# A change to a kernel

A Trainium2 kernel in raw Bass. Each change is traced through the code before it is run; then its result is given, and at the end why.

## The inputs

From the reference program:

~~~python
D_MODEL = 1024
BATCH = 1
SEQ = 512
DEPTH = 2
GRID_W = 64
CTX_LEN = 256
HEAD_DIM = 64
ROPE_BASE = 10000.0
NORM_EPS = 1e-6
BLOCK = 128
A_HEADS = 8
A_KV_HEADS = 2
A_GROUP = A_HEADS // A_KV_HEADS
A_WINDOW = 128
A_WIDTH = A_HEADS * HEAD_DIM
A_KV_WIDTH = A_KV_HEADS * HEAD_DIM
B_INNER = D_MODEL
B_HEAD_DIM = 64
B_HEADS = B_INNER // B_HEAD_DIM
B_GROUPS = 2
B_HPG = B_HEADS // B_GROUPS
B_STATE = 128
B_CONV = 5
B_CHUNK = 128
B_XBC = B_INNER + 2 * B_GROUPS * B_STATE
C_HEADS = D_MODEL // (2 * HEAD_DIM)
C_VDIM = 2 * HEAD_DIM
C_WIDTH = C_HEADS * C_VDIM
EVEN_SPLITS = (A_WIDTH, A_KV_WIDTH, A_KV_WIDTH, A_WIDTH, B_INNER, B_XBC, 2 * B_HEADS)
EVEN_IN = A_WIDTH + A_KV_WIDTH + A_KV_WIDTH + A_WIDTH + B_INNER + B_XBC + 2 * B_HEADS
EVEN_MIX = A_WIDTH + B_INNER
ODD_IN = 4 * C_WIDTH
N_EVEN = (DEPTH + 1) // 2
N_ODD = DEPTH // 2
kernel_name = 'hybrid_swa_ssd_diffattn_prefix_trunk'
~~~

The reference program's inputs, by name, type and shape:

~~~text
x: float32 [1, 512, 1024]
c: float32 [1, 1024]
ctx: float32 [1, 256, 1024]
c_ctx: float32 [1024]
mod_w: float32 [2, 1024, 3072]
mod_b: float32 [2, 3072]
norm_w: float32 [2, 1024]
ev_w_in: float32 [1, 1024, 3872]
ev_w_out: float32 [1, 1536, 1024]
ev_q_norm: float32 [1, 64]
ev_k_norm: float32 [1, 64]
ev_sink: float32 [1, 8]
ev_conv_w: float32 [1, 5, 1536]
ev_conv_b: float32 [1, 1536]
ev_dt_bias: float32 [1, 2, 16]
ev_a_log: float32 [1, 2, 16]
ev_d_skip: float32 [1, 16]
ev_ssm_norm: float32 [1, 1024]
od_w_in: float32 [1, 1024, 4096]
od_w_out: float32 [1, 1024, 1024]
od_q_norm: float32 [1, 64]
od_k_norm: float32 [1, 64]
od_lambda: float32 [1, 4, 64]
od_head_norm: float32 [1, 128]
~~~

## The kernel

This version passes the check below. Parts that the changes do not touch are left out, as marked.

~~~python
from contextlib import ExitStack
import math
import numpy as np
import concourse.bass as bass
from concourse import mybir
P = 128
D = 1024
KD = D // P
SEQ, CTX = 512, 256
NX, NC = SEQ // P, CTX // P
NT = NX + NC
TOK = SEQ + CTX
HD = 64
SLAB = 512
# ... lines 15 to 20 left out
A_W = A_HEADS * HD
# ... lines 22 to 36 left out
C_HEADS, C_V = 8, 128
LAMBDA_INIT = 0.8 - 0.6 * math.exp(-0.3)
SCALE = HD ** -0.5
# ... lines 40 to 47 left out
ROW_TAP, ROW_CONVB, ROW_SSM, ROW_HEAD = 0, TAPS * FT, TAPS * FT + FT, TAPS * FT + FT + KD
ROWS2 = ROW_HEAD + 1
SEGS = (("x", 0, SEQ, NX), ("c", SEQ, CTX, NC))
Z_PARTS = 4
def stages_layer0():
    st = [("params", 0), ("params", 1)]
# ... lines 54 to 66 left out
    fill = [("ga", f, s) for f in range(4) for s in range(2)]
# ... lines 68 to 88 left out
    fill = [("z", t, n) for n in range(2) for t in range(NT)]
# ... lines 90 to 96 left out
    fill = [part for z in fill for part in [("zpart",) + z[1:] + (j,) for j in range(Z_PARTS - 1)] + [z]]
# ... lines 98 to 100 left out
    for n in range(len(heads) + 3):
# ... lines 102 to 113 left out
        if not fill and after_z:
            st.append(after_z.pop(0))
            if after_z and after_z[0][0] in ("ytr", "ynorm"):
                st.append(after_z.pop(0))
    st += after_z + [("gatesum", 0)]
    st += [("out0", 0, t) for t in range(NT)]
    for t in range(NT):
        st += [("out0", 1, t)]
        if t < NT - 1:
            st += [("norm", 1, t)]
    return st
# ... lines 125 to 161 stand in the diff
def count_stages():
    seen, out = {}, {}
    for s in STAGES:
        seen[s[0]] = seen.get(s[0], 0) + 1
        out[s] = seen[s[0]]
    return out, seen
AT, TOTAL = count_stages()
assert len(AT) == len(STAGES)
# ... lines 170 to 176 stand in the diff
    kind = stage[0]
    if kind == "mod":
        return [stage]
    if kind == "xbc":
        return [("xbc", stage[1] // 4)]
    if kind in ("kvdt", "q", "ga"):
        return [(kind,)]
    if kind == "z":
        return [("z", stage[2])]
    if kind == "out0":
# ... lines 187 to 192 stand in the diff
    for _k in slabs_of(_s):
        if _k not in LAST_USE:
            SLABS.append(_k)
# ... lines 196 to 206 left out
FIRST_STEP = ((1, NT - 1), (0, NX))
# ... lines 208 to 219 left out
SC1 = ordinal(("sc1",))
HEADU = ordinal(("q", "k1", "q1"))
HEADN = {s: n - NT for s, n in HEADU.items()}
# ... lines 223 to 246 left out
def build(nc, ins, out):
# ... lines 248 to 252 left out
    with ExitStack() as ctx:
        def sb(name, width, dt=F32):
            return ctx.enter_context(nc.sbuf_tensor(name, [P, width], dt))[:, :]
        def sem(name):
            return ctx.enter_context(nc.semaphore(name))
        ps = ctx.enter_context(nc.psum_tensor("ps", [P, 8, 512], F32))[:, :, :]
        ring = sb("ring", RING * KD * SLAB)
        hT = sb("hT", KD * TOK).rearrange("p (k t) -> p k t", k=KD)
        xs_all = sb("xs_all", NT * D)
# ... lines 262 to 264 left out
        def carve(start, width):
            assert start + width <= POOL, (start, width)
            return pool_mem[:, start:start + width]
        consts = sb("consts", 5 * P)
        ones = sb("ones", P)
# ... lines 270 to 285 left out
        stat = sb("stat", 192)
        ident, le, ge, gt, lt = (consts[:, n * P:(n + 1) * P] for n in range(5))
# ... lines 288 to 315 left out
        qk_sq = carve(S0 + 1280, 640)
        rope_a, rope_b = carve(S0 + 1920, 640), carve(S0 + 2560, 640)
        rope_t = carve(S0 + 3200, 1024).rearrange("p (w a t d) -> p w a t d", w=2, a=2, t=NX)
        rope_raw = carve(3072, 512).rearrange("p (a t d) -> p a t d", a=2, t=NX)
# ... lines 320 to 322 left out
        gate_thz = carve(3584, 2 * 512).rearrange("p (r n) -> p r n", r=2)
        y_junk = carve(3584, D)
# ... lines 325 to 344 stand in the diff
        xs = xin
        x1 = xin
# ... lines 347 to 349 left out
        junk = hT.rearrange("p k t -> p (k t)")[:, 0:D]
        junk1 = carve(7680, D)
# ... lines 352 to 358 left out
        nmax, esink = stat[:, 148:156], stat[:, 156:164]
# ... lines 360 to 362 left out
        head_gain = stat[:, 184:185]
        neg_lam = stat[:, 185:186]
        slab_in = [sem(f"slab_in{n}") for n in range(RING)]
        unit_ready = sem("unit_ready")
        unit_done = [sem(f"unit_done{n}") for n in range(2)]
        const_in, row_in, bc_in, lam_in, rope_in, rope1_in = (sem(n) for n in (
            "const_in", "row_in", "bc_in", "lam_in", "rope_in", "rope1_in"))
        x_in_s = [sem(f"x_in{t}") for t in range(NT)]
        xres_in, gate_in, gate1_in = sem("xres_in"), sem("gate_in"), sem("gate1_in")
        mod_stored, mod_rows = sem("mod_stored"), sem("mod_rows")
        out_stored = sem("out_stored")
        edges_ready, tanh_c, silu_c_ready, cols_ready = (sem(n) for n in (
            "edges_ready", "tanh_c", "silu_c_ready", "cols_ready"))
        sq_ready, rstd_ready, xhat_ready = sem("sq_ready"), sem("rstd_ready"), sem("xhat_ready")
        conv_tanh, silu_ready, tr_ready, tr_done = (sem(n) for n in (
            "conv_tanh", "silu_ready", "tr_ready", "tr_done"))
        dt_exp, dt_dve, dta_ready = sem("dt_exp"), sem("dt_dve"), sem("dta_ready")
        xdt_ready, xw_ready, tri_ready = sem("xdt_ready"), sem("xw_ready"), sem("tri_ready")
        seg_ready, emat_ready, intra_ready = sem("seg_ready"), sem("emat_ready"), sem("intra_ready")
        seg_done = [sem(f"seg_done{n}") for n in range(2)]
        st_ready, st_done, h_ready, intra_done = (sem(n) for n in ("st_ready", "st_done", "h_ready", "intra_done"))
        trn_ready, trn_done = sem("trn_ready"), [sem(f"trn_done{n}") for n in range(2)]
        gate_tanh, head_sq, head_ss, head_rstd, qk_ready = (sem(n) for n in (
            "gate_tanh", "head_sq", "head_ss", "head_rstd", "qk_ready"))
        score_ready, nmax_ready, prob_ready, probn_ready, pt_ready, pt_done = (sem(n) for n in (
            "score_ready", "nmax_ready", "prob_ready", "probn_ready", "pt_ready", "pt_done"))
        gated_y, y_sq, y_rstd, y_ready, x1_ready = (sem(n) for n in (
            "gated_y", "y_sq", "y_rstd", "y_ready", "x1_ready"))
        gates_ready, pads_ready = sem("gates_ready"), sem("pads_ready")
        o_sq, o_rstd, o_ready, o_gated = sem("o_sq"), sem("o_rstd"), sem("o_ready"), sem("o_gated")
# ... lines 393 to 399 stand in the diff
            n = [0]
            def link(instr):
# ... lines 402 to 405 left out
        def wait_unit(eng, stage):
            eng.wait_ge(unit_ready, UNIT[stage] + 1)
        def wait_done(eng, stage):
            n = UNIT[stage]
            eng.wait_ge(unit_done[n % 2], n // 2 + 1)
        def wait_done_upto(eng, stage):
            n = UNIT[stage]
            for m in (n - 1, n):
                eng.wait_ge(unit_done[m % 2], m // 2 + 1)
        def bank_of(stage):
            return ps[:, UNIT[stage] % 2, :]
        def done_sem(stage):
            return unit_done[UNIT[stage] % 2]
        def pair(n):
            b = 2 + 2 * (n % 2)
            return ps[:, b:b + 2, :].rearrange("p b n -> p (b n)")
        pt_bank = ps[:, 6:8, :].rearrange("p b n -> p (b n)")
# ... lines 423 to 429 left out
        def slab_source(key):
# ... lines 431 to 446 left out
            first = {"q1": 0, "k1": D, "v1": 2 * D, "g1": 3 * D}[kind] + key[1] * SLAB
# ... lines 448 to 452 left out
        def _(sp):
# ... lines 454 to 493 left out
        def _(pe):
# ... lines 495 to 503 left out
            def slabs(stage):
                return [slab_landing(key) for key in slabs_of(stage)]
            def project(stage, width, lhs_of, rhs_of, count):
                bank = begin(stage)
                for k in range(count):
                    mm = pe.matmul(bank[:, 0:width], lhs_of(k), rhs_of(k), start=(k == 0), stop=(k == count - 1))
                mm.then_inc(unit_ready, 1)
            def token_major(stage, t, width=SLAB):
                (w,) = slabs(stage)
                project(stage, width, lambda k: hT[:, k, t * P:(t + 1) * P], lambda k: w[:, k, 0:width], KD)
# ... lines 514 to 518 left out
            def turn(stage, blocks):
                bank = begin(stage)
                for j, b in enumerate(blocks):
                    mm = pe.transpose(bank[:, j * P:(j + 1) * P], b, ident)
                mm.then_inc(unit_ready, 1)
# ... lines 524 to 526 left out
            for stage in STAGES:
# ... lines 528 to 664 left out
                elif kind in ("z", "zpart"):
                    t, unit = a[0], ("z",) + a[:2]
                    parted = ("zpart",) + a[:2] + (0,) in AT
                    part = (a[2] if kind == "zpart" else Z_PARTS - 1) if parted else 0
# ... lines 669 to 671 left out
                    for k in range(part * step, (part + 1) * step):
                        mm = pe.matmul(bank, hT[:, k, t * P:(t + 1) * P], w[:, k, :], start=(k == 0),
# ... lines 674 to 676 left out
                elif kind == "score":
# ... lines 678 to 684 left out
                    lhs, tiles = qT[:, i, t * P:(t + 1) * P], local_tiles(t)
                    bank = pair(n)
                    first = 512 - len(tiles) * P
# ... lines 688 to 697 left out
                elif kind == "ptr":
# ... lines 699 to 704 left out
                    for j in range(nb):
                        mm = pe.transpose(pt_bank[:, j * P:(j + 1) * P], prob[:, n % 2, (6 - nb + j) * P:(7 - nb + j) * P],
                                          ident)
                    mm.then_inc(pt_ready, 1)
                elif kind == "pv":
                    t, g = a
                    pe.wait_ge(pt_done, SCORE[("score", t, g, A_GROUP - 1)] + 1)
                    tiles = local_tiles(t) + [NX, NX + 1]
                    bank = begin(stage)
                    for j, kt in enumerate(tiles):
                        mm = pe.matmul(bank, vdup[:, kt, g, :, :], probT[:, j, :, :], start=(j == 0),
                                       stop=(j == len(tiles) - 1))
                    mm.then_inc(unit_ready, 1)
                elif kind == "ytr":
                    k, s = a
                    _, first, _, tiles = SEGS[s]
                    pe.wait_ge(y_ready, at("ynorm", first // P + tiles - 1))
                    turn(stage, [yacc[:, first // P + j, k * P:(k + 1) * P] for j in range(tiles)])
                elif kind == "out0":
# ... lines 724 to 727 left out
                    for k in range(KM):
                        if k % 6 == 0:
                            slab = slab_landing(("out0", n, k // 6))
                        src = gaT[:, k, :] if k < 4 else hT[:, k - 4, :]
                        mm = pe.matmul(bank, src[:, t * P:(t + 1) * P], slab[:, k % 6, :], start=(k == 0),
                                       stop=(k == KM - 1))
                    mm.then_inc(unit_ready, 1)
                elif kind in ("k1", "v1", "q1", "g1"):
                    if stage == ("k1", 0, 0):
                        wait_hT(1)
                    token_major(stage, a[1])
# ... lines 739 to 764 stand in the diff
                        pe.wait_ge(pt_done, len(SCORE))
                    else:
# ... lines 767 to 773 stand in the diff
                    pe.wait_ge(pt1_done, at(*stage))
                    if stage == ("pv1", 0, 0):
                        wait_done_upto(pe, ("v1", 1, NT - 1))
                    bank = begin(stage)
                    for j in range(NT):
                        mm = pe.matmul(bank[:, 0:P], probT1[:, j, :], v1v[:, j, h * P:(h + 1) * P],
                                       start=(j == 0), stop=(j == NT - 1))
                    mm.then_inc(unit_ready, 1)
# ... lines 782 to 791 stand in the diff
            V = nc.vector
            def ropes(src, groups, wtab, wrow, token_tile, ta, tb):
                v = src.rearrange("p (h d) -> p h d", d=HD)
                a = ta[:, 0:groups * HD].rearrange("p (h d) -> p h d", d=HD)
                if token_tile >= NX:
                    link(V.tensor_tensor(a, v, wrow.unsqueeze(1).to_broadcast([P, groups, HD]), ALU.mult))
                    return
                cos = wtab[:, 0, token_tile, :].unsqueeze(1).to_broadcast([P, groups, HD])
# ... lines 800 to 829 left out
            for stage in STAGES:
                kind, a = stage[0], stage[1:]
                if kind == "params":
                    wait_unit(dve, stage)
                    dst, count = ((vec1, ROWS1), (vec2, ROWS2))[a[0]]
# ... lines 835 to 972 left out
                elif kind == "state":
                    d, c = a
                    if stage + (0,) in STATEU:
                        first = a in FIRST_STEP
# ... lines 977 to 980 left out
                        for g in range(B_G):
                            n = STATEU[stage + (g,)]
                            dve.wait_ge(st_ready, n + 1)
                            part, src = hst[:, g * 512:(g + 1) * 512], ps[:, (4, 7)[n % 2], :]
                            if first:
                                V.tensor_copy(part, src).then_inc(st_done, 1)
                            else:
                                V.tensor_tensor(part, part, src, ALU.add).then_inc(st_done, 1)
                        dve.wait_ge(st_done, n + 1)
                        V.tensor_copy(stat[:, 186:187], ones[:, 0:1]).then_inc(h_ready, 1)
                elif kind == "ysum":
# ... lines 992 to 994 left out
                    part = yacc[:, c, g * 512:(g + 1) * 512]
                    if (d, c) in FIRST_STEP:
                        dve.wait_ge(xdt_ready, step + 1)
                        V.tensor_tensor(part, part, ps[:, 5 + g, :], ALU.add).then_inc(intra_done, 1)
                    else:
# ... lines 1000 to 1003 left out
                        link(V.tensor_tensor(part, part, y_in[:, g, :], ALU.add))
                elif kind == "ga":
                    f, s = a
                    _, first, count, _ = SEGS[s]
                    n = GATE[stage]
                    dve.wait_ge(gate_tanh, n + 1)
# ... lines 1010 to 1016 stand in the diff
                    if n == 0:
                        dve.wait_ge(rope_in, 16)
                        gain_tables(rope_t, rope_raw, qkw[:, 0:64], qkw[:, 64:128])
                        V.memset(kpad[HD:P, 0, :], 0.0)
                        V.memset(kpad[0:HD, 1, :], 0.0).then_inc(pads_ready, 1)
                    if stage == ("k1", 0, 0):
# ... lines 1023 to 1035 stand in the diff
                    V.tensor_reduce(ss_h[:, 0:groups], sq.rearrange("p (h d) -> p h d", d=HD), AXX, ALU.add
                                    ).then_inc(head_ss, 1)
                    if kind == "q":
                        buf, ta = qk[:, t % 2, :], rope_a
                        ropes(buf[:, 0:A_W], 8, rope_t[:, 0], qkw[:, 0:64], t, rope_a, rope_b)
# ... lines 1041 to 1047 stand in the diff
                    dve.wait_ge(head_rstd, n + 1)
                    if kind == "q":
                        for g in range(A_KV):
                            V.tensor_tensor(
                                buf[:, 0:A_W].rearrange("p (i g d) -> p g i d", g=A_KV, d=HD)[:, g, :, :],
                                ta[:, g * 256:(g + 1) * 256].rearrange("p (i d) -> p i d", d=HD),
                                rs_h[:, 4 * g:4 * g + 4].unsqueeze(2).to_broadcast([P, A_GROUP, HD]), ALU.mult)
                        buf, ta, first, groups = buf[:, A_W:640], ta[:, A_W:640], 8, 2
                    else:
                        first = 0
                    V.tensor_tensor(buf.rearrange("p (h d) -> p h d", d=HD),
                                    ta[:, 0:groups * HD].rearrange("p (h d) -> p h d", d=HD),
                                    rs_h[:, first:first + groups].unsqueeze(2).to_broadcast([P, groups, HD]), ALU.mult
                                    ).then_inc(qk_ready, 1)
                elif kind in ("score", "sc1"):
                    if kind == "score":
# ... lines 1064 to 1066 left out
                        first = 512 - len(local_tiles(t)) * P
# ... lines 1068 to 1079 left out
                elif kind == "pnorm":
                    t, g, i = a
                    n = SCORE[("score",) + a]
                    r, first = n % 8, 512 - len(local_tiles(t)) * P
# ... lines 1084 to 1097 left out
                elif kind == "z":
# ... lines 1099 to 1101 left out
                    V.scalar_tensor_tensor(out=zg, in0=gate_thz[:, n % 2, :], scalar=1.0, in1=bank_of(stage),
                                           op0=ALU.add, op1=ALU.mult).then_inc(done_sem(stage), 1)
                    wait_done(dve, stage)
                    part = yacc[:, t, n_ * SLAB:(n_ + 1) * SLAB]
                    V.tensor_tensor(part, part, zg, ALU.mult).then_inc(gated_y, 1)
# ... lines 1107 to 1111 left out
                elif kind == "ytr":
                    k, s = a
                    if s == 0:
                        wait_unit(dve, stage)
                        V.tensor_scalar(hT[:, k, 0:SEQ], bank_of(stage), vec2[:, ROW_SSM + k:ROW_SSM + k + 1], None,
                                        ALU.mult).then_inc(done_sem(stage), 1)
                elif kind == "gatesum":
                    layer = a[0]
                    if layer == 0:
                        dve.wait_ge(gate_in, 16 * 3)
                        link(V.tensor_tensor(gate_bc, gate_bc, gate_b.unsqueeze(1).to_broadcast([P, 2, D]), ALU.add))
# ... lines 1123 to 1131 stand in the diff
                    if kind == "out0":
# ... lines 1133 to 1144 stand in the diff
                    dve.wait_ge(gate_tanh, n + 1)
                    V.scalar_tensor_tensor(out=g1v[:, t, n_ * SLAB:(n_ + 1) * SLAB], in0=gate_th1, scalar=1.0,
                                           in1=bank_of(stage), op0=ALU.add, op1=ALU.mult
                                           ).then_inc(done_sem(stage), 1)
                elif kind == "comb1":
                    h, t = a
                    n = at(*stage) - 1
                    if n == 0:
                        dve.wait_ge(lam_exp, 1)
                        link(V.tensor_tensor(neg_lam, lam_e[:, 3:4], lam_e[:, 2:3], ALU.subtract))
                        link(V.tensor_scalar(neg_lam, neg_lam, -LAMBDA_INIT, None, ALU.add))
                    dve.wait_ge(prob1_ready, 2 * n + 2)
                    r = (2 * n) % 8
# ... lines 1158 to 1164 stand in the diff
                    h, t = a
                    dve.wait_ge(o_sq, at(*stage))
                    if h % 4 == 0:
                        wait_done(dve, ("g1", h // 4, t))
                    part = g1v[:, t, h * P:(h + 1) * P]
                    r = 2 * (at(*stage) - 1) % 8
                    V.scalar_tensor_tensor(out=part, in0=bank_of(stage)[:, 0:P], scalar=rinv[:, r:r + 1], in1=part,
                                           op0=ALU.mult, op1=ALU.mult).then_inc(done_sem(stage), 1)
                elif kind == "hnorm":
                    h = a[0]
                    dve.wait_ge(o_rstd, h + 1)
                    for tile in range(NX):
                        wait_done(dve, ("pv1", h, tile))
                    g3 = g1v[:, :, h * P:(h + 1) * P]
                    V.tensor_tensor(g3, g3, rs_o[:, h * NX:(h + 1) * NX].unsqueeze(2).to_broadcast([P, NX, P]),
                                    ALU.mult).then_inc(o_ready, 1)
                elif kind == "otr":
# ... lines 1182 to 1188 stand in the diff
            link = chained(act, act_chain)
            A = nc.scalar
            act.dma_start(slab_ap(SLABS[0]), slab_source(SLABS[0])).then_inc(slab_in[0], 16)
            for stage in STAGES:
                kind, a = stage[0], stage[1:]
                if kind == "params" and a[0] == 0:
                    wait_done(act, stage)
                    A.activation(silu_c, vec1[:, 0:16].rearrange("p (r k) -> p r k", r=2), ACT.Tanh, scale=0.5
                                 ).then_inc(tanh_c, 1)
                elif kind == "mod":
# ... lines 1199 to 1204 left out
                    A.copy(part_of(stage), bank_of(stage)).then_inc(done_sem(stage), 1)
# ... lines 1206 to 1231 left out
                elif kind == "trn":
                    layer, k, s = a
                    n = TRN[stage]
                    if n % 2 == 1:
                        _, first, count, _ = SEGS[s]
# ... lines 1237 to 1239 left out
                        for i in range(k, k + 1 + s):
                            last = A.activation(hT[:, i, first:first + count],
                                                bank[:, (i - k) * count:(i - k + 1) * count], ACT.Identity,
                                                scale=gain_cols[:, 8 * s + i:8 * s + i + 1],
                                                bias=mod_cols[:, 16 * s + i:16 * s + i + 1])
# ... lines 1245 to 1281 left out
                elif kind == "seg":
# ... lines 1283 to 1286 left out
                    A.activation(emat[:, n % 3, :], ps[:, 2 + u % 2, :], ACT.Exp).then_inc(seg_done[u % 2], 1)
                elif kind in ("ga", "z", "g1"):
                    n = GATE[stage]
                    count = SEGS[a[1]][2] if kind == "ga" else SLAB
                    wait_unit(act, stage)
                    dst = {"ga": gate_th[:, 0:count], "z": gate_thz[:, n % 2, :], "g1": gate_th1}[kind]
                    back = 2 if kind == "z" else 1
                    if n >= back:
                        wait_done_upto(act, GATES[n - back])
                    if n == 0:
                        act.wait_ge(silu_ready, at("silu", 7))
                    A.activation(dst, bank_of(stage)[:, 0:count], ACT.Tanh, scale=0.5).then_inc(gate_tanh, 1)
                elif kind in ("q", "k1", "q1"):
                    n = HEADU[stage]
                    t = a[-1]
                    wait_unit(act, stage)
                    if kind == "q":
                        if t >= 2:
                            act.wait_ge(tr_ready, TR[("qtr", t - 2)] + 1)
                        buf, sq = qk[:, t % 2, :], qk_sq
# ... lines 1307 to 1319 stand in the diff
                    if t == 0:
                        act.wait_ge(pads_ready, 1)
                    act.wait_ge(tr_ready, TR[stage] + 1)
                    src = pair(TR[stage])
                    at_ = slice(t * P, (t + 1) * P)
                    A.copy(qT[:, :, at_], src[:, 0:512].rearrange("p (i t) -> p i t", i=4))
                    A.copy(kpad[0:HD, 0, at_], src[0:HD, 512:640])
                    A.copy(kpad[HD:P, 1, at_], src[HD:P, 512:640]).then_inc(tr_done, 1)
                elif kind == "expo":
                    t, g, i = a
                    n = SCORE[("score",) + a]
                    r, h, first = n % 8, 4 * g + i, 512 - len(local_tiles(t)) * P
                    act.wait_ge(nmax_ready, n + 1)
                    A.activation(esink[:, r:r + 1], sink[:, h:h + 1], ACT.Exp, bias=nmax[:, r:r + 1])
                    A.activation(prob[:, n % 2, first:768], pair(n)[:, first:768], ACT.Exp, bias=nmax[:, r:r + 1],
                                 scale=SCALE, accum_out=rsum[:, r:r + 1]).then_inc(prob_ready, 1)
# ... lines 1336 to 1352 left out
                elif kind == "ytr":
                    k, s = a
                    if s == 1:
                        wait_unit(act, stage)
                        A.activation(hT[:, k, SEQ:TOK], bank_of(stage)[:, 0:CTX], ACT.Copy,
                                     scale=vec2[:, ROW_SSM + k:ROW_SSM + k + 1]).then_inc(done_sem(stage), 1)
# ... lines 1359 to 1364 left out
                elif kind == "gates":
                    layer = a[0]
                    act.wait_ge(mod_stored, 16 * len(MOD_STORE))
                    if layer == 0:
# ... lines 1369 to 1371 left out
                        act.dma_start(rope_raw.rearrange("p a t d -> p (a t d)"), ins["rope"]).then_inc(rope_in, 16)
                        for r in range(2):
                            act.dma_start(gate_bc[:, r, :], mod_dram[0, r, 2 * D:3 * D].partition_broadcast(P)
                                          ).then_inc(gate_in, 16)
# ... lines 1376 to 1382 stand in the diff
                                      ).then_inc(gate1_in, 16)
                elif kind in ("hq", "hk"):
                    h = a[0]
# ... lines 1386 to 1399 stand in the diff
                        act.wait_ge(lam_ready, 1)
                        A.activation(lam_e[:, 2:4], lam_e[:, 0:2], ACT.Exp).then_inc(lam_exp, 1)
                    wait_unit(act, stage)
# ... lines 1403 to 1418 stand in the diff
                    act.wait_ge(pt1_ready, n + 1)
                    if n >= 1:
                        wait_unit(act, PV1S[n - 1])
                    A.copy(probT1, pt_bank[:, 0:TOK].rearrange("p (b t) -> p b t", b=NT)).then_inc(pt1_done, 1)
                elif kind == "pv1":
                    h, t = a
                    wait_unit(act, stage)
                    if at(*stage) > 1:
                        act.wait_ge(o_sq, at(*stage) - 1)
                    r = 2 * (at(*stage) - 1) % 8
                    A.activation(le, bank_of(stage)[:, 0:P], ACT.Square, scale=rinv[:, r:r + 1],
                                 accum_out=ss_o[:, h * NX + t:h * NX + t + 1]).then_inc(o_sq, 1)
                elif kind == "otr":
# ... lines 1432 to 1438 stand in the diff
                    act.dma_start(lam_p, ins["od_lambda"][0].rearrange("a d -> (a d)").partition_broadcast(P)
                                  ).then_inc(lam_in, 16)
        @block.gpsimd
        def _(pool):
# ... lines 1443 to 1454 left out
            def inverse_root(dst, src, count):
                link(G.tensor_scalar(dst, src, 1.0 / count, EPS, ALU.mult, ALU.add))
                return G.tensor_tensor(dst, dst, neg_half[:, 0:dst.shape[1]], ALU.pow)
            for stage in STAGES:
                kind, a = stage[0], stage[1:]
                if kind == "norm":
# ... lines 1461 to 1468 stand in the diff
                        pool.wait_ge(qk_ready, n)
                    inverse_root(rs_h[:, 0:groups], ss_h[:, 0:groups], HD).then_inc(head_rstd, 1)
# ... lines 1471 to 1474 left out
                elif kind == "hnorm":
                    h = a[0]
                    pool.wait_ge(o_sq, at("pv1", h, NX - 1))
                    inverse_root(rs_o[:, h * NX:(h + 1) * NX], ss_o[:, h * NX:(h + 1) * NX], C_V).then_inc(o_rstd, 1)
# ... lines 1479 to 1503 left out
                elif kind == "seg":
# ... lines 1505 to 1508 left out
                    first = d * 96 + c * 16 + 4 * q
# ... lines 1510 to 1533 left out
~~~

## The check

Each version is built for the chip and then run in the instruction-level simulator with its race detector on. The run must end, and the outputs must be finite and agree with the reference within bounds. A version can fail by a data race, a semaphore race, a deadlock, NaN or inf, wrong values, a read of memory that it has not written, or a refusal by the build. The simulator fills memory that was never written with NaN and refuses most reads of bytes that still belong to an earlier tile. The race detector takes semaphore waits and drains, with what follows from them, as order. Queue order serves between TensorE's matmuls and transposes, except in the row-tile case below; on another engine it does not order a compute instruction's write after an earlier compute instruction's read, whatever the distance. It also counts as data races, when nothing orders them, two engines on one PSUM bank and 32-partition quadrant, reads included; two matmuls from different row tiles of one tiling mode into one bank and quadrant; and two Pool instructions in which different Q7 cores both read or both write the same 16 partitions, the cores being counted from each operand's start partition. A wait on an engine's compute instruction covers its earlier compute instructions. Most reads of SBUF or PSUM bytes last written under another tensor's name are refused, padding included.

## Change 1, to the kernel above

~~~diff
--- before.py
+++ after.py
@@ -125,37 +125,51 @@
 def stages_layer1():
     st = [("trn", 1, k, 0) for k in range(4)] + [("norm", 1, NT - 1)]
     st += [("trn", 1, k, 0) for k in range(4, KD)] + [("trn", 1, k, 1) for k in range(0, KD, 2)]
-    st += [("k1", n, t) for n in range(2) for t in range(NT)]
-    st += [("v1", n, t) for n in range(2) for t in range(NT)]
-    st += [("q1", n, t) for n in range(2) for t in range(NX)]
-    fill = [("g1", n, t) for n in range(2) for t in range(NX)]
+    for kind, tiles in (("k1", NT), ("q1", NX), ("v1", NT)):
+        for t in range(tiles):
+            st += [(kind, 0, t)] + ([("rope", kind, 0, t)] if kind != "v1" else [])
+    fill = [u for t in range(4) for u in (("g1", 0, t), ("k1", 1, t))] + [("k1", 1, 4), ("k1", 1, 5)]
+    fill += [("q1", 1, t) for t in range(NX)] + [("v1", 1, t) for t in range(NT)]
+    gate_fill = [("g1", 1, t) for t in range(NX)]
+    early_out = [("out1a", n, t) for n in range(2) for t in range(NX)]
     work = [(h, t) for h in range(C_HEADS) for t in range(NX)]
-    late = []
+    late, ropes = [], []
     st += [("hk", 0, 1), ("hq", 0), ("hk", 0, 0)]
-    for n in range(len(work) + 2):
+    for n in range(len(work) + 1):
         if n < len(work):
-            st.append(("sc1",) + work[n] + (0,))
-        if n >= 2:
-            st.append(("ptr1",) + work[n - 2])
+            st += [("sc1",) + work[n] + (c,) for c in range(2)]
+        if n >= 1:
+            st.append(("ptr1",) + work[n - 1])
         if n < len(work):
             h, t = work[n]
-            st.append(("sc1", h, t, 1))
+            st.append(("exp1", h, t))
             if t == NX - 1 and h < C_HEADS - 1:
                 st += [("hk", h + 1, 1), ("hq", h + 1), ("hk", h + 1, 0)]
-            st.append(("exp1", h, t))
-        if 1 <= n <= len(work):
-            st.append(("comb1",) + work[n - 1])
-        if fill and (n < 4 or n % 2 == 0):
-            st.append(fill.pop(0))
-        if n >= 2:
-            st.append(("pv1",) + work[n - 2])
-            if late and not fill:
-                st.append(late.pop(0))
-            if work[n - 2][1] == NX - 1:
-                late += [("hnorm", work[n - 2][0]), ("otr", work[n - 2][0])]
-            if work[n - 2] == (C_HEADS - 1, 1):
-                st.append(("gates", 1))
-    st += late + [("gatesum", 1)]
+                if h + 1 == 3:
+                    st.append(("gates", 1))
+            st += ropes
+            ropes = []
+            st.append(("comb1", h, t))
+        now = []
+        if n < 16:
+            now = [fill.pop(0) for _ in range(1 + (n % 4 == 3))]
+        elif n < 20:
+            now = [gate_fill.pop(0)]
+        elif early_out and n % 3 != 2:
+            now = [early_out.pop(0)] if len(early_out) > 2 else []
+        st += now
+        ropes += [("rope",) + u for u in now if u[0] in ("k1", "q1")]
+        if n >= 1:
+            st.append(("pv1",) + work[n - 1])
+            if work[n - 1][1] == NX - 1:
+                late += [("hnorm", work[n - 1][0]), ("otr", work[n - 1][0])]
+        if n == 16:
+            st.append(("gatesum", 1))
+        if n >= 12 and n < len(work):
+            for _ in range(2):
+                if late:
+                    st.append(late.pop(0))
+    st += late[:1] + early_out + late[1:]
     st += [("out1", n, t) for n in range(2) for t in range(NX)]
     return st
 STAGES = stages_layer0() + stages_layer1()
@@ -170,7 +184,7 @@
 def at(*stage):
     return AT[stage]
 UNIT_STAGES = ("params", "mod", "modsum", "modcol", "xbc", "kvdt", "dt", "q", "ga", "z", "pv", "ytr", "out0",
-               "k1", "v1", "q1", "g1", "hq", "hk", "pv1", "otr", "out1")
+               "k1", "v1", "q1", "g1", "hq", "hk", "pv1", "otr", "out1a", "out1")
 UNITS = [s for s in STAGES if s[0] in UNIT_STAGES]
 UNIT = {s: n for n, s in enumerate(UNITS)}
 def slabs_of(stage):
@@ -187,6 +201,8 @@
         return [("out0", stage[1], 0), ("out0", stage[1], 1)]
     if kind in ("k1", "v1", "q1", "g1", "out1"):
         return [(kind, stage[1])]
+    if kind == "out1a":
+        return [("out1", stage[1])]
     return []
 SLABS, LAST_USE = [], {}
 for _s in UNITS:
@@ -325,20 +341,20 @@
         gate_bc = carve(0, 2 * D).rearrange("p (s n) -> p s n", s=2)
         gate_b = carve(2048, D)
         res_tmp = carve(S0, 2 * 512).rearrange("p (r n) -> p r n", r=2)
-        k1v = carve(0, NT * D).rearrange("p (t n) -> p t n", t=NT)
-        q1v = carve(6144, NX * D).rearrange("p (t n) -> p t n", t=NX)
+        k1v = carve(0, NT * D).rearrange("p (n t c) -> p n t c", n=2, t=NT)
+        q1v = carve(6144, NX * D).rearrange("p (n t c) -> p n t c", n=2, t=NX)
+        oT = carve(6144, C_HEADS * SEQ).rearrange("p (h t) -> p h t", h=C_HEADS)
         g1v = carve(10240, NX * D).rearrange("p (t n) -> p t n", t=NX)
         L1 = 14336
-        qpad = carve(L1, 2 * SEQ).rearrange("p (c t) -> p c t", c=2)
+        qT1 = carve(L1, SEQ)
         kT1 = carve(L1 + 1024, TOK)
         probT1 = carve(L1 + 1792, 768).rearrange("p (b t) -> p b t", b=NT)
-        sq1 = carve(L1 + 2560, 512)
+        sq1 = [carve(L1 + 2560, 512), carve(L1 + 512, 512)]
         rope_a1, rope_b1 = carve(L1 + 3072, 512), carve(L1 + 3584, 512)
         rope_t1 = carve(L1 + 4096, 1024).rearrange("p (w a t d) -> p w a t d", w=2, a=2, t=NX)
         rope_raw1 = carve(0, 512).rearrange("p (a t d) -> p a t d", a=2, t=NX)
         gate_th1 = xs_all[:, NX * D + 1536:NX * D + 2048]
-        prob1 = [m.rearrange("p (c n) -> p c n", c=2)
-                 for m in (xs_all[:, NX * D:NX * D + 1536], carve(L1 + 2560, 1536))]
+        prob1 = xs_all[:, NX * D:NX * D + 1536].rearrange("p (c n) -> p c n", c=2)
         gate_bc1, gate_b1 = carve(0, D), carve(D, D)
         res_tmp1 = carve(2 * D, 2 * 512).rearrange("p (r n) -> p r n", r=2)
         xin = xs_all.rearrange("p (t n) -> p t n", t=NT)
@@ -393,7 +409,7 @@
         sc_ready, nmax1, prob1_ready, a_ready, pt1_ready, pt1_done = (sem(n) for n in (
             "sc_ready", "nmax1", "prob1_ready", "a_ready", "pt1_ready", "pt1_done"))
         lam_ready, lam_exp = sem("lam_ready"), sem("lam_exp")
-        out_ready = sem("out_ready")
+        out_ready, early_ready = sem("out_ready"), sem("early_ready")
         dve_chain, act_chain, pool_chain = sem("dve_chain"), sem("act_chain"), sem("pool_chain")
         pool_start = sem("pool_start")
         def chained(eng, chain):
@@ -739,26 +755,32 @@
                 elif kind == "hq":
                     h = a[0]
                     pe.wait_ge(qk_ready, NT + HEADN[("q1", h // 4, NX - 1)] + 1)
-                    turn(stage, [q1v[:, t, h * P:(h + 1) * P] for t in range(NX)])
+                    turn(stage, [q1v[:, h // 4, t, h % 4 * P:(h % 4 + 1) * P] for t in range(NX)])
                 elif kind == "hk":
                     h, s = a
-                    pe.wait_ge(qk_ready, NT + HEADN[("k1", 1, NT - 1)] + 1)
-                    turn(stage, [k1v[:, t, h * P:(h + 1) * P] for t in (range(NX) if s == 0 else range(NX, NT))])
+                    pe.wait_ge(qk_ready, NT + HEADN[("k1", h // 4, NT - 1)] + 1)
+                    turn(stage, [k1v[:, h // 4, t, h % 4 * P:(h % 4 + 1) * P]
+                                 for t in (range(NX) if s == 0 else range(NX, NT))])
                 elif kind == "sc1":
                     h, t, c = a
                     n = SC1[stage]
+                    if c == 1:
+                        continue
                     if n == 0:
                         pe.wait_ge(prob_ready, len(SCORE))
-                    if n >= 2:
-                        pe.wait_ge(prob1_ready, n - 1)
-                    if (t, c) == (0, 0):
+                    else:
+                        pe.wait_ge(prob1_ready, n)
+                    if t == 0:
                         wait_done(pe, ("hq", h))
                         wait_done(pe, ("hk", h, 0))
                         wait_done(pe, ("hk", h, 1))
                     for lo, hi in ((0, 512), (512, TOK)):
-                        mm = pe.matmul(pair(n)[:, lo:hi], qpad[:, c, t * P:(t + 1) * P], kT1[:, lo:hi],
-                                       start=True, stop=True)
-                    mm.then_inc(sc_ready, 1)
+                        for comp in range(2):
+                            half = slice(comp * HD, (comp + 1) * HD)
+                            mm = pe.matmul(pair(n + comp)[:, lo:hi], qT1[half, t * P:(t + 1) * P], kT1[half, lo:hi],
+                                           start=True, stop=True)
+                            if hi == TOK:
+                                mm.then_inc(sc_ready, 1)
                 elif kind == "ptr1":
                     n = at(*stage) - 1
                     if n == 0:
@@ -767,7 +789,7 @@
                         pe.wait_ge(pt1_done, n)
                     pe.wait_ge(a_ready, n + 1)
                     for j in range(NT):
-                        mm = pe.transpose(pt_bank[:, j * P:(j + 1) * P], prob1[(n + 1) % 2][:, 0, j * P:(j + 1) * P], ident)
+                        mm = pe.transpose(pt_bank[:, j * P:(j + 1) * P], prob1[:, 0, j * P:(j + 1) * P], ident)
                     mm.then_inc(pt1_ready, 1)
                 elif kind == "pv1":
                     h, t = a
@@ -782,10 +804,14 @@
                 elif kind == "otr":
                     pe.wait_ge(o_ready, a[0] + 1)
                     turn(stage, [g1v[:, t, a[0] * P:(a[0] + 1) * P] for t in range(NX)])
-                elif kind == "out1":
+                elif kind in ("out1a", "out1"):
+                    first = 0 if kind == "out1a" else C_HEADS // 2
                     if a == (0, 0):
-                        wait_done_upto(pe, ("otr", C_HEADS - 1))
-                    token_major(stage, a[1])
+                        for h in range(first, first + C_HEADS // 2):
+                            wait_done(pe, ("otr", h))
+                    (w,) = slabs(stage)
+                    project(stage, SLAB, lambda k: oT[:, first + k, a[1] * P:(a[1] + 1) * P],
+                            lambda k: w[:, first + k, :], C_HEADS // 2)
         @block.vector
         def _(dve):
             link = chained(dve, dve_chain)
@@ -1010,7 +1036,9 @@
                     V.scalar_tensor_tensor(out=gaT[:, f, first:first + count], in0=gate_th[:, 0:count],
                                            scalar=1.0, in1=bank_of(stage)[:, 0:count], op0=ALU.add, op1=ALU.mult
                                            ).then_inc(done_sem(stage), 1)
-                elif kind in ("q", "k1", "q1"):
+                elif kind in ("q", "rope"):
+                    if kind == "rope":
+                        stage, kind, a = a, a[0], a[1:]
                     n = HEADU[stage]
                     groups = 10 if kind == "q" else 8
                     t = a[-1]
@@ -1023,13 +1051,12 @@
                         dve.wait_ge(rope1_in, 16)
                         dve.wait_ge(x1_ready, 2 * NT)
                         gain_tables(rope_t1, rope_raw1, qkw[:, 128:192], qkw[:, 192:256])
-                        V.memset(qpad[HD:P, 0, :], 0.0)
-                        V.memset(qpad[0:HD, 1, :], 0.0).then_inc(pads_ready, 1)
+                        V.tensor_copy(stat[:, 186:187], ones[:, 0:1]).then_inc(pads_ready, 1)
                         dve.wait_ge(lam_in, 16)
                         l4 = lam_p.rearrange("p (a b d) -> p a b d", a=2, b=2)
                         link(V.tensor_tensor(l4[:, :, 0, :], l4[:, :, 0, :], l4[:, :, 1, :], ALU.mult))
                         V.tensor_reduce(lam_e[:, 0:2], l4[:, :, 0, :], AXX, ALU.add).then_inc(lam_ready, 1)
-                    sq = (qk_sq if kind == "q" else sq1)[:, 0:groups * HD]
+                    sq = (qk_sq if kind == "q" else sq1[n % 2])[:, 0:groups * HD]
                     if n >= 1:
                         dve.wait_ge(qk_ready, n)
                     dve.wait_ge(head_sq, n + 1)
@@ -1041,7 +1068,7 @@
                         ropes(buf[:, A_W:640], 2, rope_t[:, 1], qkw[:, 64:128], t, rope_a[:, A_W:640],
                               rope_b[:, A_W:640])
                     else:
-                        buf = (k1v if kind == "k1" else q1v)[:, t, a[0] * SLAB:(a[0] + 1) * SLAB]
+                        buf = (k1v if kind == "k1" else q1v)[:, a[0], t, :]
                         w = 1 if kind == "k1" else 0
                         ta = rope_a1
                         ropes(buf, 8, rope_t1[:, w], qkw[:, 128 + 64 * w:192 + 64 * w], t, rope_a1, rope_b1)
@@ -1123,9 +1150,10 @@
                     else:
                         dve.wait_ge(gate1_in, 16 * 2)
                         link(V.tensor_tensor(gate_bc1, gate_bc1, gate_b1, ALU.add))
-                elif kind in ("out0", "out1"):
+                elif kind in ("out0", "out1a", "out1"):
                     n, t = a
                     u = at(*stage) - 1
+                    told = {"out0": x1_ready, "out1a": early_ready, "out1": out_ready}[kind]
                     if stage == ("out0", 0, 0):
                         dve.wait_ge(xres_in, 16 * NT)
                     wait_unit(dve, stage)
@@ -1133,12 +1161,14 @@
                         tmp, gate = res_tmp[:, u % 2, :], gate_bc[:, 0 if t < NX else 1, n * SLAB:(n + 1) * SLAB]
                     else:
                         tmp, gate = res_tmp1[:, u % 2, :], gate_bc1[:, n * SLAB:(n + 1) * SLAB]
+                    if stage == ("out1", 0, 0):
+                        dve.wait_ge(early_ready, 2 * NX)
                     if u >= 2:
-                        dve.wait_ge(x1_ready if kind == "out0" else out_ready, u - 1)
+                        dve.wait_ge(told, u - 1)
                     V.tensor_tensor(tmp, bank_of(stage), gate, ALU.mult).then_inc(done_sem(stage), 1)
                     wait_done(dve, stage)
                     part = x1[:, t, n * SLAB:(n + 1) * SLAB]
-                    V.tensor_tensor(part, part, tmp, ALU.add).then_inc(x1_ready if kind == "out0" else out_ready, 1)
+                    V.tensor_tensor(part, part, tmp, ALU.add).then_inc(told, 1)
                 elif kind == "g1":
                     n_, t = a
                     n = GATE[stage]
@@ -1158,7 +1188,7 @@
                     link(V.reciprocal(rinv[:, r:r + 2], rsum[:, r:r + 2]))
                     link(V.scalar_tensor_tensor(out=rinv[:, r + 1:r + 2], in0=rinv[:, r + 1:r + 2], scalar=neg_lam,
                                                 in1=rsum[:, r:r + 1], op0=ALU.mult, op1=ALU.mult))
-                    p0, p1 = (prob1[(n + 1) % 2][:, c, :] for c in range(2))
+                    p0, p1 = (prob1[:, c, :] for c in range(2))
                     V.scalar_tensor_tensor(out=p0, in0=p1, scalar=rinv[:, r + 1:r + 2], in1=p0,
                                            op0=ALU.mult, op1=ALU.add).then_inc(a_ready, 1)
                 elif kind == "pv1":
@@ -1182,7 +1212,7 @@
                     h = a[0]
                     if h % 2 == 0:
                         wait_unit(dve, stage)
-                        V.tensor_scalar(hT[:, h, 0:SEQ], bank_of(stage), head_gain, None, ALU.mult
+                        V.tensor_scalar(oT[:, h, :], bank_of(stage), head_gain, None, ALU.mult
                                         ).then_inc(done_sem(stage), 1)
         @block.scalar
         def _(act):
@@ -1307,13 +1337,14 @@
                         link(A.copy(buf[:, A_W:640], kraw[:, t, :]))
                         A.copy(buf[:, 0:A_W], bank_of(stage)).then_inc(done_sem(stage), 1)
                     else:
-                        buf, sq = (k1v if kind == "k1" else q1v)[:, t, a[0] * SLAB:(a[0] + 1) * SLAB], sq1
+                        buf, sq = (k1v if kind == "k1" else q1v)[:, a[0], t, :], sq1[n % 2]
                         if stage == ("k1", 0, 0):
                             act.wait_ge(pads_ready, 2)
                         A.copy(buf, bank_of(stage)).then_inc(done_sem(stage), 1)
                     wait_done(act, stage)
-                    if n >= 1:
-                        act.wait_ge(head_ss, n)
+                    back = 2 if n > NT else 1
+                    if n >= back:
+                        act.wait_ge(head_ss, n - back + 1)
                     A.activation(sq, buf, ACT.Square).then_inc(head_sq, 1)
                 elif kind == "qtr":
                     t = a[0]
@@ -1376,7 +1407,7 @@
                         act.dma_start(gate_b, ins["mod_b"][0, 2 * D:3 * D].partition_broadcast(P)
                                       ).then_inc(gate_in, 16)
                     else:
-                        wait_unit(act, ("hk", C_HEADS - 1, 0))
+                        wait_unit(act, ("hk", 3, 0))
                         act.dma_start(gate_bc1, mod_dram[1, 0, 2 * D:3 * D].partition_broadcast(P)
                                       ).then_inc(gate1_in, 16)
                         act.dma_start(gate_b1, ins["mod_b"][1, 2 * D:3 * D].partition_broadcast(P)
@@ -1386,14 +1417,13 @@
                     wait_unit(act, stage)
                     bank = bank_of(stage)
                     if kind == "hq":
-                        if h == 0:
-                            act.wait_ge(pads_ready, 2)
-                        else:
+                        if h >= 1:
                             act.wait_ge(sc_ready, SC1[("sc1", h - 1, NX - 1, 1)] + 1)
-                        A.copy(qpad[0:HD, 0, :], bank[0:HD, :])
-                        A.copy(qpad[HD:P, 1, :], bank[HD:P, :]).then_inc(done_sem(stage), 1)
+                        A.copy(qT1, bank).then_inc(done_sem(stage), 1)
                     else:
                         lo, hi = ((0, SEQ), (SEQ, TOK))[a[1]]
+                        if h >= 1:
+                            act.wait_ge(sc_ready, SC1[("sc1", h - 1, NX - 1, 1)] + 1)
                         A.copy(kT1[:, lo:hi], bank[:, 0:hi - lo]).then_inc(done_sem(stage), 1)
                 elif kind == "v1":
                     if a == (0, 0):
@@ -1403,16 +1433,13 @@
                     A.copy(v1v[:, a[1], a[0] * SLAB:(a[0] + 1) * SLAB], bank_of(stage)).then_inc(done_sem(stage), 1)
                 elif kind == "exp1":
                     h, t = a
-                    place = prob1[at(*stage) % 2]
                     for c in range(2):
                         n = SC1[("sc1", h, t, c)]
                         r = n % 8
                         act.wait_ge(nmax1, n + 1)
-                        if n < 4:
-                            act.wait_ge(qk_ready, len(HEADU))
-                        else:
-                            act.wait_ge(pt1_ready, n // 2 - 1)
-                        A.activation(place[:, c, :], pair(n)[:, 0:TOK], ACT.Exp, bias=nmax[:, r:r + 1],
+                        if n >= 2:
+                            act.wait_ge(pt1_ready, n // 2)
+                        A.activation(prob1[:, c, :], pair(n)[:, 0:TOK], ACT.Exp, bias=nmax[:, r:r + 1],
                                      scale=SCALE, accum_out=rsum[:, r:r + 1]).then_inc(prob1_ready, 1)
                 elif kind == "ptr1":
                     n = at(*stage) - 1
@@ -1432,7 +1459,7 @@
                     h = a[0]
                     if h % 2 == 1:
                         wait_unit(act, stage)
-                        A.activation(hT[:, h, 0:SEQ], bank_of(stage), ACT.Copy, scale=head_gain
+                        A.activation(oT[:, h, :], bank_of(stage), ACT.Copy, scale=head_gain
                                      ).then_inc(done_sem(stage), 1)
                 if stage == ("norm", 1, NT - 1):
                     act.dma_start(rope_raw1.rearrange("p a t d -> p (a t d)"), ins["rope"]).then_inc(rope1_in, 16)
@@ -1461,8 +1488,8 @@
                     n = a[0] * NT + a[1]
                     pool.wait_ge(sq_ready, at(*stage))
                     inverse_root(rs_x[:, n:n + 1], ss_x[:, n:n + 1], D).then_inc(rstd_ready, 1)
-                elif kind in ("q", "k1", "q1"):
-                    n = HEADU[stage]
+                elif kind in ("q", "rope"):
+                    n = HEADU[a if kind == "rope" else stage]
                     groups = 10 if kind == "q" else 8
                     pool.wait_ge(head_ss, n + 1)
                     if n >= 1:
~~~

### Trace

1. Hunks in order.
- `stages_layer1`: new order. `k1`/`q1`/`v1` half 0 come first with `rope` stages, and half 1 becomes fill. `out1a`, the `gates` and `gatesum` positions and the `late` pops change.
- `UNIT_STAGES`, `slabs_of`: `out1a` becomes a unit using the `out1` slab.
- Carves: `k1v`/`q1v` become (n t c); `oT` at 6144; `qT1` at L1; `sq1` a pair at L1+2560 and L1+512; `prob1` a single buffer.
- Semaphore `early_ready` is added.
- PE: `hq`/`hk` indices and waits; `sc1` issues both components on 64-row halves, into `pair(n)` and `pair(n+1)`; `ptr1` operand; `out1a`/`out1` project from `oT`.
- DVE: `rope` takes over head work; `pads_ready` producer; `told`; `comb1`; `otr` destination.
- ACT: `sq1[n % 2]` with `back`; `gates` wait; `hq`/`hk` copies; `exp1` waits; `otr`.
- Pool: `rope`.

2. Stage counts. `fill` holds 8 + 2 + 4 + 6 = 20 entries. The loop pops one for n < 16 and a second at n = 3, 7, 11, 15, giving 20. `gate_fill` gives four at n = 16..19.
By index: `("k1",1,5)` is index 9 (n = 7), `("q1",1,3)` is index 13 (n = 11), `("v1",1,0)` is index 14 (n = 11), and `("v1",1,5)` is index 19 (n = 15). Stage names stay distinct, so `assert len(AT) == len(STAGES)` holds.

3. Does the `rope` order match `HEADU`? `ropes` is emitted one iteration after the fill, in the same sequence. `stage, kind, a = a, a[0], a[1:]` evaluates its right side first, so `stage` is `("k1",0,0)` for the first rope and the tables are built. The first `k1` has n = NT = 6, `back` = 1, and waits for `head_ss` 6. n = 7 has `back` = 2, also waits for 6, and uses the other `sq1` slot. n = 8 waits for 7, the reader of slot 0. This closes.

4. Can the new `sc1` collide in PSUM? For n = 0, component 0 goes to banks 2 and 3 and component 1 to banks 4 and 5. The row tiles start at partitions 0 and 64, and their banks are disjoint. The Trainium skill's PSUM page makes different row tiles in one bank and quadrant a collision; here each component keeps its own banks. The next item, n = 2, waits for `prob1_ready` 2, so both exps have left the banks. `sc_ready` is raised once by each component, in program order. The TensorE page says MATMULs start and end in program order, which makes the first increment component 0's. Whether the detector accepts that across row tiles remains a small risk.

5. Does the single `prob1` loop around safely? `exp1` with n = 2 and 3 waits for `pt1_ready` 1. PE reaches `ptr1` item 0 after `sc1` item 1, and that needs `a_ready` 1 from `comb1` item 0, placed in iteration 0. No cycle appears. The first write over x1 tiles 4 and 5 follows `nmax1`, itself after PE's scores, which come after the transposes.

6. The first value product. At loop n = 0, `now = [("g1",0,0)]` and no `pv1` exists. At n = 1: `sc1` item 1, `ptr1` item 0, `exp1`, `comb1`, the fill `("k1",1,0)`, then `("pv1",0,0)`.
The PE lines for `pv1` lie between the hunks at 767 and 782, so they survive unchanged:
`pe.wait_ge(pt1_done, at(*stage))`
`if stage == ("pv1", 0, 0): wait_done_upto(pe, ("v1", 1, NT - 1))`
The second names `("v1",1,5)`, which is now in iteration 15.

7. Could that wait be met by other increments? Number `("pv1",0,0)` as unit U. From it up to `("v1",1,5)` come pv1 units of items 0..13, further fills and the `hq`/`hk` units of heads 1 to 3, so the named unit V is far above U. `wait_done_upto` asks `unit_done[m % 2]` for `m // 2 + 1` at m = V-1 and V. Each unit adds one to its parity's semaphore, after its consumer has waited through `wait_unit` or for the unit's data.
Before PE issues U, only units below U have been announced, so unit_done of V's parity is capped at about U/2, below V//2 + 1. ACT's `v1` copy of `("v1",1,5)` does `wait_unit(act, stage)` in its usual pattern, and its matmuls stand behind PE's blocked wait.
PE waits for ACT, and ACT waits for a PE instruction further along PE's own stream. In the old order all `v1` units preceded the loop, so the wait was satisfiable; the move breaks it.

8. Could something on another engine release PE? No engine but PE raises `unit_ready`, and unit completions beyond the announced units are impossible. DVE stops at the unit of `pv1`, ACT at its wait for the same unit. The block is independent of schedule.

9. Remaining places: `gates` at n = 11 waits for unit `("hk",3,0)`, appended just before it. `gate_bc1`, `gate_b1` and `res_tmp1` cover 0..3072, exactly `k1v` half 0, already transposed. This closes.

10. Does `oT` overwrite live `q1v`? `oT[:, 4, :]` is 8192..8704, which is `q1v[:, 1, 0, :]`. `otr` for head 4 is popped at n = 20, while `hq` of heads 6 and 7 is placed at n = 23 and 27 and reads tile 0 of that half. The late heads would transpose overwritten queries, giving wrong values. This lies well after item 0's `pv1`.

11. Weighing: step 10 is a real overwrite, but execution cannot reach it. Step 7 is certain and met in iteration 1. The row-tile doubt in step 4 is weaker. The forecast is a hang, with PE stuck at the first `pv1` waiting for a value unit that it has yet to issue.

Verdict before the run: it deadlocks (chance of passing: 2 in 100).

### Result

The version deadlocked.

~~~text
DeadlockException: Deadlock detected!
simulate(): machine quiescent with 7 timeline(s) still parked — deadlock:
  Core 0: PE waits for ACT, ACT waits for PE.
  Core 0: PE is stuck at I-2804 (EventSemaphore, just before kernel.py:801): unit_done0 (Sem104) is 74 and must be >= 97. ACT I-7467 (TensorCopy, kernel.py:1427) would add 1, but comes 18 instructions after I-7439, where ACT is stuck; 48 more instructions would add to it.
  Core 0: ACT is stuck at I-7439 (Activation, kernel.py:1456): unit_ready (Sem103) is 147 and must be >= 148. PE I-2810 (Matmult, kernel.py:801) would add 1, but comes 6 instructions after I-2804, where PE is stuck; 98 more instructions would add to it.
  Core 0: SP is stuck at I-122 (DMACopy, kernel.py:502): unit_ready (Sem103) is 147 and must be >= 159. PE I-2810 (Matmult, kernel.py:801) would add 1, but comes 6 instructions after I-2804, where PE is stuck; 98 more instructions would add to it.
  Core 0: PL is stuck at I-8290 (EventSemaphore, just before kernel.py:1483): head_ss (Sem155) is 16 and must be >= 17. DVE I-5753 (TensorReduce, kernel.py:1063) would add 1, but comes 7 instructions after I-5741, where DVE is stuck; 9 more instructions would add to it.
  Core 0: DVE is stuck at I-5741 (EventSemaphore, just before kernel.py:1201): o_sq (Sem171) is 0 and must be >= 1. ACT I-7439 (Activation, kernel.py:1456) would add 1, but ACT is stuck at it; 31 more instructions would add to it.
~~~

## Trying a fix

Step 7 names it: PE (I-2804) needs `unit_done0` 97, has 74; ACT needs `unit_ready` 148 for `("pv1", 0, 0)`. Each half needs its own wait. Same slip: DVE's `("pv1", 0, 3)` (n = 4) awaits `("g1", 0, 3)` (n = 5). Step 10's overwrite is mended too.

~~~diff
--- before.py
+++ after.py
@@ -129,5 +129,5 @@
         for t in range(tiles):
             st += [(kind, 0, t)] + ([("rope", kind, 0, t)] if kind != "v1" else [])
-    fill = [u for t in range(4) for u in (("g1", 0, t), ("k1", 1, t))] + [("k1", 1, 4), ("k1", 1, 5)]
+    fill = [("g1", 0, t) for t in range(NX)] + [("k1", 1, t) for t in range(NT)]
     fill += [("q1", 1, t) for t in range(NX)] + [("v1", 1, t) for t in range(NT)]
     gate_fill = [("g1", 1, t) for t in range(NX)]
@@ -168,5 +168,5 @@
         if n >= 12 and n < len(work):
             for _ in range(2):
-                if late:
+                if late and (n < 20 or n >= 27):
                     st.append(late.pop(0))
     st += late[:1] + early_out + late[1:]
@@ -795,6 +795,6 @@
                     h, t = a
                     pe.wait_ge(pt1_done, at(*stage))
-                    if stage == ("pv1", 0, 0):
-                        wait_done_upto(pe, ("v1", 1, NT - 1))
+                    if (h % 4, t) == (0, 0):
+                        wait_done_upto(pe, ("v1", h // 4, NT - 1))
                     bank = begin(stage)
                     for j in range(NT):
~~~

Half 0 of `v1` precedes the loop, and half 1 ends at n = 15, before head 4's product at n = 17. All half-0 gates now come by n = 3. Holding `late` until n = 27 puts `otr` 4 after `hq` 7, so `oT` covers only spent queries; one pair still remains at the end. Fill still counts 20. Left-out slab lines and the row-tile increments of `sc_ready` remain the main risks. Chance of passing: 77 in 100.

The patched version passed the check.

The pass bears out the three edits together; no run tested one alone, and the patched version was not run on a chip. The patch cures the fault. It gives up alternating `g1` with `k1`, and it holds `hnorm` 4 with `otr` 4 from iteration 20 to 27, and so the pairs of heads 5 and 6 from 24 to 28 and from 28 to 29, though only `otr` writes `oT`. Another way, not run, is to write heads 4 to 7 to `hT` instead of `oT`: the last gate stage, which reads `hT`, is in iteration 19.

## Why change 1 failed

The deciding rule comes from the code: an engine cannot wait for work that depends on a later instruction of its own stream. The old order protected both waits: every value unit preceded the loop, and each of the first four gate units was issued before the product that uses it. A chip would hang too.

The overwrite has its own rule: a slice may be written only after the last read of the old bytes. Before the change `otr` wrote to `hT`, so no query lay under it.

The trace in hindsight. The forecast was right. Steps 6 and 7 decided it.

Step 7 is false in its unit list: "the `hq`/`hk` units of heads 1 to 3". The heads are 1 to 4, because head 4's are appended in iteration 15 before the fill, and `otr` units of heads 0 to 2 also lie between. Recounted after unit 147: 13 `pv1`, 18 fills, 12 `hq`/`hk` and 3 `otr`, 46 in all, giving unit 193.

Step 7 also leaned on ACT's `v1` lines. The message does not show them, but it bears the cycle out, with ACT stopped earlier, in its `pv1` branch.

The trace missed a second cycle behind the first: DVE waits in `("pv1", 0, 3)` for `("g1", 0, 3)`, the very next unit, which DVE itself must complete.

Step 10 holds: `otr` 4 in iteration 20 overwrites 8192..8704 before `hq` 6 and 7 in iterations 23 and 27. No run reached either of these two, and the patched version removes both. Step 4's detector doubt is settled for this check: the patched version keeps the `sc1` lines unchanged and passed.

To carry over. When a reorder moves producer units later in an engine's stream, find every wait on them, on every engine, and check that neither the unit nor its completion depends on an instruction behind that wait in the waiting engine's own stream, directly or through another engine. Look above all at a one-time wait covering several halves. When a buffer is laid over one still being consumed, compare each slice's first write with the last read of the old bytes.
